# A change to a kernel

A Trainium2 kernel in raw Bass. Each change is traced through the code before it is run; then its result is given, and at the end why.

## The inputs

From the reference program:

~~~python
D_MODEL = 1024
BATCH = 1
SEQ = 256
DEPTH = 2
HEAD_DIM = 64
A_HEADS = D_MODEL // (4 * HEAD_DIM)
A_VDIM = 2 * HEAD_DIM
B_HEADS = D_MODEL // (2 * HEAD_DIM)
C_HEADS = D_MODEL // HEAD_DIM
Q_BLOCK = 128
N_GROUPS = 4
EXPERTS_PER_GROUP = 4
N_EXPERTS = N_GROUPS * EXPERTS_PER_GROUP
TOP_K = 2
D_EXPERT = D_MODEL
MOE_BLOCK = 128
EPS = 1e-6
N_EVEN = (DEPTH + 1) // 2
N_ODD = DEPTH // 2
kernel_name = 'hybrid_diff_stickbreak_fox_hmoe'
_drawn_inputs = setup_inputs
def setup_inputs(seed: int = 0) -> dict:
    key = jax.random.key(seed)
    ks = iter(jax.random.split(key, 32))
    nrm = lambda shape, scale: jax.random.normal(next(ks), shape, jnp.float32) * scale
    gain = lambda shape: 1.0 + nrm(shape, 0.02)
    d = D_MODEL
    return {
        'x': nrm((BATCH, SEQ, d), 1.0),
        'norm_mix_g': gain((DEPTH, d)),
        'norm_ffn_g': gain((DEPTH, d)),
        'ab_w_in': nrm((N_EVEN, d, 3 * d), d ** -0.5),
        'a_q_gain': gain((N_EVEN, HEAD_DIM)),
        'a_k_gain': gain((N_EVEN, HEAD_DIM)),
        'a_lam_q1': nrm((N_EVEN, HEAD_DIM), 0.1),
        'a_lam_k1': nrm((N_EVEN, HEAD_DIM), 0.1),
        'a_lam_q2': nrm((N_EVEN, HEAD_DIM), 0.1),
        'a_lam_k2': nrm((N_EVEN, HEAD_DIM), 0.1),
        'a_subln_g': gain((N_EVEN, A_VDIM)),
        'ab_w_out': nrm((N_EVEN, d, d), d ** -0.5),
        'c_w_in': nrm((N_ODD, d, 3 * d + C_HEADS), d ** -0.5),
        'c_b_f': jax.random.uniform(next(ks), (N_ODD, C_HEADS), jnp.float32, 2.0, 5.0),
        'c_q_gain': gain((N_ODD, HEAD_DIM)),
        'c_k_gain': gain((N_ODD, HEAD_DIM)),
        'c_w_out': nrm((N_ODD, d, d), d ** -0.5),
        'moe_w_group': nrm((DEPTH, d, N_GROUPS), d ** -0.5),
        'moe_b_group': nrm((DEPTH, N_GROUPS), 0.01),
        'moe_w_router': nrm((DEPTH, d, N_EXPERTS), d ** -0.5),
        'moe_b_router': nrm((DEPTH, N_EXPERTS), 0.01),
        'moe_w_gate': nrm((DEPTH, N_EXPERTS, d, D_EXPERT), d ** -0.5),
        'moe_w_up': nrm((DEPTH, N_EXPERTS, d, D_EXPERT), d ** -0.5),
        'moe_w_down': nrm((DEPTH, N_EXPERTS, D_EXPERT, d), D_EXPERT ** -0.5),
    }
def setup_inputs(seed=0):
    import zlib
    import numpy as np
    out = dict(_drawn_inputs(seed))
    spreads = {}
    factors = {'a_lam_k2': 3.506,
     'c_q_gain': 8.0,
     'c_k_gain': 5.213,
     'moe_b_group': 4.358,
     'moe_b_router': 5.781}
    for name, (base, spread) in spreads.items():
        noise = np.random.default_rng([zlib.crc32(name.encode()), seed]).standard_normal(out[name].shape)
        drawn = base * np.exp(spread * noise) if base else spread * noise
        out[name] = __import__('jax').numpy.asarray(drawn.astype(out[name].dtype))
    for name, factor in factors.items():
        out[name] = (out[name] * factor).astype(out[name].dtype)
    return out
~~~

## The kernel

This version passes the check below. Parts that the changes do not touch are left out, as marked.

~~~python
import math
from contextlib import ExitStack
import concourse.bass as bass
from concourse import mybir
F32 = mybir.dt.float32
F32R = mybir.dt.float32r
BF16 = mybir.dt.bfloat16
I32 = mybir.dt.int32
ALU = mybir.AluOpType
ACT = mybir.ActivationFunctionType
AX_X = mybir.AxisListType.X
P = 128
D = 1024
T = 256
NT = T // P
NC = D // P
HALF = D // 2
SUB = NC // 2
COLS = 512
UNITS = 6
UNIT = SUB * D
HD = 64
A_HEADS, B_HEADS, C_HEADS = 4, 8, 16
JOBS = 8
N_GROUPS, PER_GROUP = 4, 4
N_EXPERTS = N_GROUPS * PER_GROUP
NR = N_GROUPS + N_EXPERTS
RING = 11
SPARE = RING
OWN, OVER_QK, OVER_V, WOUT = range(UNITS, UNITS + 4)
QUAD = 4
QUAD_UNITS = QUAD * UNITS
LAPS = (12, 12)
SLOT_OF_UNIT = [slot for slots in LAPS for slot in range(slots)]
PLACES = [(slot, SLOT_OF_UNIT[:i].count(slot)) for i, slot in enumerate(SLOT_OF_UNIT)]
assert len(PLACES) == QUAD_UNITS and LAPS[0] == RING + 1
USES = [sum(1 for s, _ in PLACES if s == slot) for slot in range(RING + 1)]
SLOTS = 64
ROUNDS = T // SLOTS
EPS = 1e-6
NEG = -1e30
SW = 3 * P
LAYERS = 2
LAM_INIT = 0.8 - 0.6 * math.exp(-0.3 * 0)
STEPS = 2 * UNITS
SCALE = HD ** -0.5
ROOTS_EVEN = 5
BY_HALF = (0, 2, 1, 3)
EVEN_UNITS = [("norm", 0), ("norm", 4), ("v", 0), ("scaled", 8), ("plain", 12), ("v", HALF)]
ODD_UNITS = [("norm", 0), ("norm", 4), ("norm", 8), ("norm", 12), ("v", 0), ("v", HALF)]
PLAN = [EVEN_UNITS, ODD_UNITS]
SPREAD_FROM, SPREAD_TO, SPREAD_AT = (7, 9), (11, 11), (0, 2)
SCORED, ACROSS = 3, (1, 0)
class LayerSignals:
    def __init__(self, nc, ctx, layer, shared):
        def sem(name):
            return ctx.enter_context(nc.semaphore(f"{name}_{layer}"))
# ... lines 58 to 62 left out
        self.out_psum = shared["out_psum"]
        self.x_mixed = shared["x_mixed"]
# ... lines 65 to 69 left out
        self.o_ready = shared["o_ready"]
        self.scores_psum = shared["scores_psum"]
        self.exp_done = shared["exp_done"]
# ... lines 73 to 104 left out
            self.sub_spread = sem("sub_spread")
# ... lines 106 to 112 left out
def trunk(nc, x, norm_mix_g, norm_ffn_g, ab_w_in, a_q_gain, a_k_gain, a_lam_q1, a_lam_k1, a_lam_q2,
          a_lam_k2, a_subln_g, ab_w_out, c_w_in, c_b_f, c_q_gain, c_k_gain, c_w_out, moe_w_group,
          moe_b_group, moe_w_router, moe_b_router, moe_w_gate, moe_w_up, moe_w_down, out):
    with ExitStack() as ctx:
        def sb(name, shape, dt=F32):
            return ctx.enter_context(nc.sbuf_tensor(name, shape, dt))
        def sem(name):
            return ctx.enter_context(nc.semaphore(name))
        def rounded(name, shape, at):
            return nc.alloc_sbuf_tensor_at(name, shape, F32R, offset=at)
# ... lines 123 to 128 left out
        oT = hn[:, :, :].rearrange("p a (b t) -> p (a b) t", t=T)
# ... lines 130 to 170 left out
        def over_bias(name, n, at):
            return nc.alloc_sbuf_tensor_at(name, [96, n], BF16, offset=bias_at + at)
# ... lines 173 to 177 left out
        earlier = sb("earlier", [P, PER_GROUP, PER_GROUP])
# ... lines 179 to 227 left out
        bank = [ctx.enter_context(nc.psum_tensor(f"bank{i}", [P, COLS], F32)) for i in range(8)]
        ACC, GATE, UP, Y, MISC = bank[0:4], bank[4], bank[5], bank[6], bank[7]
        O_BANK, SUM_BANK = bank[6], bank[7]
        SUB_BANKS = [bank[7], bank[4]]
# ... lines 232 to 246 left out
        rest_out = sem("rest_out")
        wout_loaded = sem("wout_loaded")
        logits_psum = sem("logits_psum")
        parts_psum = sem("parts_psum")
        parts_ready = sem("parts_ready")
        rt_shift = sem("rt_shift")
        rt_exp = sem("rt_exp")
        rt_gap = sem("rt_gap")
        rt_gap_exp = sem("rt_gap_exp")
        chosen = sem("chosen")
        squares_summed = sem("squares_summed")
        slots_ready = sem("slots_ready")
        tokens_high = sem("tokens_high")
        tokens_low_made = sem("tokens_low_made")
        rank_psum = sem("rank_psum")
        shared = {name: sem(name) for name in (
            "squared", "rsq_in", "rsq_guess", "hn_ready", "w_high", "w_low",
            "out_psum", "x_mixed", "ht_psum", "ht_ready",
            "proj_psum", "proj_out", "o_psum", "o_ready", "scores_psum", "exp_done")}
        layers = []
        for i in range(LAYERS):
            layers.append(LayerSignals(nc, ctx, i, shared))
        CONSTS = 20
        FIRST_GAINS, GAINS, PARAMS = 16 * 2, 16 * 6, 16 * 13
        ROUTER, FORGET, WIN = 16 * 12, 16 * 9, 16 * 2
        w_in = [ab_w_in[0], c_w_in[0]]
        w_out = [ab_w_out[0], c_w_out[0]]
        norm_steps = [sum(2 for k, _ in units if k == "norm") for units in PLAN]
        SUBLN, SUB_AT = 4, JOBS - 2
        def is_b(layer, job):
            return layer == 0 and job >= A_HEADS
        def score_banks(layer, j):
            first = (2, 4, 0)[(j - A_HEADS) % 3] if is_b(layer, j) else 2 + 2 * (j % 2)
            return bank[first:first + 2]
        def rows(w):
            return w.rearrange("(h p s) n -> h p s n", h=2, s=SUB)
        def whole(layer, u):
            return layer == 0 and u == 0
        def split(layer, u):
            return u if layer == 0 else UNITS - 1 + u + 1
        def win_view(u):
            return ring[u][:, :].rearrange("p (c n) -> p c n", c=NC)
        def wout_view(h):
            return ring[WOUT + h][:, :].rearrange("p (c n) -> p c n", n=D)
        def expert_rhs(u, s, half):
            return ring[u][:, s * D + HALF * half:s * D + HALF * (half + 1)]
        def maps_before(layer, job):
            return job + max(0, job - A_HEADS) if layer == 0 else 2 * job
        def roots_before(layer, which):
            names = ("mix", "qk") + (("sub",) if layer == 0 else ()) + ("ffn0", "ffn1")
            return names.index(which) + 1 + ROOTS_EVEN * layer
        def squares_by(layer, which):
            counts = (("mix", NT if layer == 0 else 2 * NT), ("ffn0", 2), ("ffn1", 2))
            n = 3 * NT * layer
            for name, count in counts:
                n += count
                if name == which:
                    return n
        def scattered_all(quad, q):
            return quad * (4 * QUAD) + (4 * (QUAD - 1) + q + 1)
        def place(k, u):
            return PLACES[UNITS * k + u]
        def turns(quad, k):
            return quad * QUAD + k
        def used(s, quad, k, u):
            slot, lap = place(k, u)
            return s.unit_used[slot], quad * USES[slot] + (lap + 1)
        def spread_by(layer, j):
            groups, first = norm_steps[layer], SPREAD_FROM[layer]
            return min(groups, max(0, -(-groups * (j - first + 1) // (SPREAD_TO[layer] - first))))
        def spread(column, shape):
            return column.to_broadcast(shape)
        def by_chunk(normed, t, h, s):
            return normed[:, t, HALF * h:HALF * (h + 1)].rearrange("p (q s) -> p s q", s=SUB)[:, s, :]
        def gains(table, layer, h, n):
            g = table[:, layer, SUB * h:SUB * (h + 1)]
            return g.rearrange("p (c a) -> p c a", a=1).to_broadcast([P, SUB, n])
        def on_diagonal(maps):
            return maps[:, 0:SW].rearrange("p (b k) -> p b k", b=3)[:, 0:3:2, :]
        def map_cols(i):
            return slice(0, P) if i == 0 else slice(P, SW)
        block = ctx.enter_context(nc.Block())
        @block.sync
        def _(sp):
            for t in range(NT):
                sp.dma_start(x_sb[:, t, :], x[0, t * P:(t + 1) * P, :]).then_inc(x_loaded, 16)
            def load(dst, src, signal):
                sp.dma_start(dst, src).then_inc(signal, 16)
            def load_win(layer, u):
                for h in range(2):
                    sp.dma_start(win_view(u)[:, SUB * h:SUB * (h + 1), :],
                                 rows(w_in[layer])[h, :, :, COLS * u:COLS * (u + 1)]
                                 ).then_inc(layers[layer].unit_loaded[u], 16)
            def load_wout(layer):
                for h in range(2):
                    sp.dma_start(wout_view(h), w_out[layer].rearrange("(h c p) n -> h p c n", h=2,
                                                                      p=P)[h]
                                 ).then_inc(wout_loaded, 16)
            def load_unit(layer, slot, u, e):
                w = (moe_w_gate, moe_w_up, moe_w_down)[u // 2][layer]
                src = w[bass.ds(e, 1)].rearrange("e (h p s) n -> (e h) p (s n)", h=2, s=SUB)[u % 2]
                sp.dma_start(ring[slot][:, :], src).then_inc(layers[layer].unit_loaded[slot], 16)
            def load_gains(g, dst, i, signal):
                for h in range(2):
                    load(dst[:, i, SUB * h:SUB * (h + 1)],
                         g[i].rearrange("(h p s) -> h p s", h=2, s=SUB)[h], signal)
# ... lines 353 to 381 left out
            for layer in range(LAYERS):
# ... lines 383 to 387 left out
                load_unit(layer, OWN, OWN - UNITS, 1)
                sp.wait_ge(s.scores_psum, 2 * JOBS * (layer + 1))
                load_unit(layer, OVER_QK, OVER_QK - UNITS, 1)
                sp.wait_ge(s.o_ready, JOBS * layer + JOBS)
                load_unit(layer, OVER_V, OVER_V - UNITS, 1)
                sp.wait_ge(s.out_psum, 4 * layer + 4)
                for slot in (WOUT, WOUT + 1):
                    load_unit(layer, slot, slot - UNITS, 1)
# ... lines 396 to 421 left out
            for q in range(4):
# ... lines 423 to 427 left out
                sp.dma_start(out[0, t * P:(t + 1) * P, HALF * h:HALF * (h + 1)],
                             x_sb[:, t, HALF * h:HALF * (h + 1)]).then_inc(out_stored, 16)
            sp.wait_ge(out_stored, 64)
        @block.gpsimd
        def _(pool):
            steps = [0]
            def own(ins):
                steps[0] += 1
                ins.then_inc(pool_step, 1)
                pool.wait_ge(pool_step, steps[0])
            made_before = [0]
            def made(ins):
                made_before[0] += 1
                ins.then_inc(consts_made, 1)
                pool.wait_ge(consts_made, made_before[0])
            def select(out_ap, in_ap, pattern, cmp, base, mult, fill):
                return pool.affine_select(out=out_ap, in_=in_ap, pattern=pattern, compare_op=cmp,
                                          fill=fill, base=base, channel_multiplier=mult)
# ... lines 446 to 482 left out
        def _(act):
            act.preload_act_table_set("natural_log_exp_and_others")
            steps = [0]
            def own(ins):
                steps[0] += 1
                ins.then_inc(act_step, 1)
                act.wait_ge(act_step, steps[0])
            def sum_squares(s, t):
                act.activation(qk_flat[:, D * t:D * (t + 1)], x_sb[:, t, :], ACT.Square,
                               accum_out=ssq[:, t:t + 1]).then_inc(squares_summed, 1)
            def weights_high(layer, u):
                s = layers[layer]
                act.wait_ge(s.unit_loaded[u], WIN)
                if u >= 2:
                    act.wait_ge(s.proj_psum, STEPS * layer + 2 * (u - 1))
                for h in range(2):
                    part = slice(SUB * h, SUB * (h + 1))
                    act.activation(w_high[u % 2][:, part, :], win_view(u)[:, part, :],
                                   ACT.Copy).then_inc(s.w_high, 1)
            def root_guess(s, n, r, c0, c1, scale=1.0):
                act.wait_ge(s.rsq_in, n)
                own(act.activation(root_ln[0:r, c0:c1], root_x[0:r, c0:c1], ACT.Ln, scale=scale))
                act.activation(root_y[0:r, c0:c1], root_ln[0:r, c0:c1], ACT.Exp, scale=-0.5
                               ).then_inc(s.rsq_guess, 1)
            def slots_free(layer, j):
                s = layers[layer]
                if j >= 2 and is_b(layer, j - 2):
                    act.wait_ge(s.o_psum, JOBS * layer + j - 1)
                elif j >= 2:
                    act.wait_ge(s.t_psum, maps_before(layer, j - 1))
            def exponentials(layer, j):
                s = layers[layer]
                banks = score_banks(layer, j)
                if is_b(layer, j):
                    if j >= 2 and is_b(layer, j - 2):
                        act.wait_ge(s.t_psum, maps_before(layer, j - 1))
                    elif j >= 2:
                        act.wait_ge(s.o_psum, JOBS * layer + j - 1)
                    z = pT[:, 2 * (j % 2):2 * (j % 2) + 2, :]
                    for m in range(2):
                        act.wait_ge(s.scores_psum, 2 * JOBS * layer + 2 * j + m + 1)
                        last = act.activation(z[:, m, :], banks[m][:, 0:SW], ACT.Abs)
                    own(last)
# ... lines 526 to 528 left out
                for m in range(2):
# ... lines 530 to 534 left out
                    for i in range(NT):
                        k = 2 * m + i
                        last = act.activation(probs[:, slot, map_cols(i)], b[:, map_cols(i)], ACT.Exp,
                                              bias=nmax[:, j % 2, k:k + 1],
                                              accum_out=rsum[:, j % 2, k:k + 1])
                    last.then_inc(s.exp_done, 1)
            def second(layer, j):
                s = layers[layer]
                if is_b(layer, j):
                    slots_free(layer, j)
                    for m in range(2):
                        slot = 2 * (j % 2) + m
                        act.wait_ge(s.t_psum, maps_before(layer, j) + m + 1)
                        act.activation(probs[:, slot, :], score_banks(layer, j)[m][:, 0:SW], ACT.Exp
                                       ).then_inc(s.exp_done, 1)
                    return
                act.wait_ge(s.t_psum, maps_before(layer, j) + 1)
                if j >= 2:
                    act.wait_ge(s.o_psum, JOBS * layer + j - 1)
                act.activation(pT[:, 2 * (j % 2), :], bank[0][:, 0:SW], ACT.Copy).then_inc(s.pt_act, 1)
            def output(layer, j):
                s = layers[layer]
                act.wait_ge(s.o_psum, JOBS * layer + j + 1)
                act.activation(oT[:, j, :], O_BANK[:, 0:T], ACT.Copy).then_inc(s.o_ready, 1)
                if layer == 0 and j < A_HEADS:
                    act.wait_ge(s.o_ready, JOBS * layer + j + 1)
                    act.activation(o_squares[:, j, :], oT[:, j, :], ACT.Square
                                   ).then_inc(s.o_squared, 1)
            for layer in range(LAYERS):
# ... lines 564 to 609 left out
                for t in range(NT):
                    for h in range(2):
                        act.wait_ge(s.x_mixed, 4 * layer + 2 * t + h + 1)
                        act.activation(unread[2 * t + h],
                                       x_sb[:, t, HALF * h:HALF * (h + 1)], ACT.Square,
# ... lines 615 to 623 left out
                def leave_gathered(n):
                    act.wait_ge(s.gathered, n)
                    act.activation(gathered_sb, MISC[:, :], ACT.Copy).then_inc(s.gather_out, 1)
# ... lines 627 to 641 left out
                for q in (2, 3):
                    act.wait_ge(s.scattered, scattered_all(last_quad, q))
                    if layer + 1 == LAYERS:
                        act.activation(x_sb[:, 1, HALF * (q - 2):HALF * (q - 1)], ACC[q][:, :],
                                       ACT.Copy).then_inc(rest_out, 1)
                        continue
                    act.activation(qk_flat[:, HALF * q:HALF * (q + 1)], ACC[q][:, :], ACT.Square,
                                   accum_out=ssq[:, q:q + 1]).then_inc(squares_summed, 1)
                for q in range(2 if layer + 1 < LAYERS else 0):
                    act.wait_ge(s.moe_out, q + 1)
                    act.activation(qk_flat[:, HALF * q:HALF * (q + 1)],
                                   x_sb[:, 0, HALF * q:HALF * (q + 1)], ACT.Square,
                                   accum_out=ssq[:, q:q + 1]).then_inc(squares_summed, 1)
        @block.vector
        def _(dve):
            steps = [0]
            def own(ins):
                steps[0] += 1
                ins.then_inc(dve_step, 1)
                dve.wait_ge(dve_step, steps[0])
            ts, tt, stt = nc.vector.tensor_scalar, nc.vector.tensor_tensor, nc.vector.scalar_tensor_tensor
            def root_in(s, src, r, c0, c1, count):
                ts(root_x[0:r, c0:c1], src, 1.0 / count, EPS, ALU.mult, ALU.add).then_inc(s.rsq_in, 1)
            def root_out(s, n, r, c0, c1):
                xs, ys, tmp = root_x[0:r, c0:c1], root_y[0:r, c0:c1], root_t[0:r, c0:c1]
                dve.wait_ge(s.rsq_guess, n)
                own(stt(tmp, xs, -0.5, ys, ALU.mult, ALU.mult))
                own(tt(tmp, tmp, ys, ALU.mult))
                return stt(ys, tmp, 1.5, ys, ALU.add, ALU.mult)
            def root(s, n, src, r, c0, c1, count):
                root_in(s, src, r, c0, c1, count)
                return root_out(s, n, r, c0, c1)
            def leave_transposed(layer, n, table, groups, first_bank):
                s = layers[layer]
                for g in groups:
                    t, h = g // 2, g % 2
                    place_of_g = g if n else BY_HALF.index(g)
                    dve.wait_ge(s.ht_psum, 8 * layer + 4 * n + place_of_g + 1)
                    tt(hT[:, SUB * h:SUB * (h + 1), P * t:P * (t + 1)],
                       bank[first_bank + g][:, :].rearrange("p (c t) -> p c t", c=SUB),
                       gains(table, layer, h, P), ALU.mult).then_inc(s.ht_ready, 1)
            def mix_norm(layer):
                s = layers[layer]
                dve.wait_ge(squares_summed, squares_by(layer, "mix"))
                if layer == 0:
                    own(root(s, roots_before(layer, "mix"), ssq[:, 0:NT], P, 0, NT, D))
                else:
                    xs, ys, tmp = root_x[:, 0:NT], root_y[:, 0:NT], root_t[:, 0:NT]
                    halves = ssq[:, :].rearrange("p (t h) -> p h t", h=2)
                    stt(xs, halves[:, 0, :], D * EPS, halves[:, 1, :], ALU.add, ALU.add
                        ).then_inc(s.rsq_in, 1)
                    dve.wait_ge(s.rsq_guess, roots_before(layer, "mix"))
                    own(stt(tmp, xs, -0.5 / D, ys, ALU.mult, ALU.mult))
                    own(tt(tmp, tmp, ys, ALU.mult))
                    own(stt(ys, tmp, 1.5, ys, ALU.add, ALU.mult))
                for t in range(NT):
                    ts(rooted[:, t, :], x_sb[:, t, :], root_y[:, t:t + 1], None, ALU.mult
                       ).then_inc(s.hn_ready, 1)
                dve.wait_ge(first_gains, FIRST_GAINS)
                if layer > 0:
                    dve.wait_ge(gains_loaded, GAINS)
                leave_transposed(layer, 0, gain_mix, BY_HALF, 2)
            def mixed_and_normed(layer):
                s = layers[layer]
                def add(q):
                    dve.wait_ge(s.out_psum, 4 * layer + q + 1)
                    xq = x_sb[:, q // 2, HALF * (q % 2):HALF * (q % 2 + 1)]
                    tt(xq, bank[2 + q][:, :], xq, ALU.add).then_inc(s.x_mixed, 1)
                def norm(t):
                    xs, ys, tmp = root_x[:, t:t + 1], root_y[:, t:t + 1], root_t[:, t:t + 1]
                    dve.wait_ge(squares_summed, squares_by(layer, f"ffn{t}"))
                    stt(xs, ssq[:, 2 * t:2 * t + 1], D * EPS, ssq[:, 2 * t + 1:2 * t + 2], ALU.add,
                        ALU.add).then_inc(s.rsq_in, 1)
                    dve.wait_ge(s.rsq_guess, roots_before(layer, f"ffn{t}"))
                    own(stt(tmp, xs, -0.5 / D, ys, ALU.mult, ALU.mult))
                    own(tt(tmp, tmp, ys, ALU.mult))
                    stt(ys, tmp, 1.5, ys, ALU.add, ALU.mult).then_inc(s.hn_ready, 1)
                dve.wait_ge(gains_loaded, GAINS)
                add(0)
                add(1)
                norm(0)
                add(2)
                leave_transposed(layer, 1, gain_ffn, (0, 1), 0)
                nc.vector.tensor_reduce(
                    sum_parts, ident[:, :].rearrange("p (j n) -> p n j", j=4)[:, 0:NR, :], AX_X, ALU.add)
                add(3)
                leave_transposed(layer, 1, gain_ffn, (2, 3), 0)
                dve.wait_ge(parts_psum, NT * (layer + 1))
                nc.vector.tensor_copy(parts[:, P:T], GATE[:, 0:P]).then_inc(parts_ready, 1)
                norm(1)
            def make_tables():
                dve.wait_ge(params_loaded, PARAMS)
                dve.wait_ge(consts_made, CONSTS)
                tt(earlier[:, :, :], desc4[:, :].rearrange("p (a j) -> p a j", a=1).to_broadcast(
                    [P, PER_GROUP, PER_GROUP]),
                   desc4[:, :].rearrange("p (e a) -> p e a", a=1).to_broadcast([P, PER_GROUP, PER_GROUP]),
                   ALU.is_gt)
                own(ts(g_qk[:, :, 0:1], g_qk[:, :, 0:1], SCALE, None, ALU.mult))
                own(ts(g_sub[:, :], g_sub[:, :], 1.0 - LAM_INIT, None, ALU.mult))
                for m in range(2):
                    last = tt(lam_prod[:, m, :], lam_in[:, 2 * m, :], lam_in[:, 2 * m + 1, :], ALU.mult)
# ... lines 743 to 751 left out
            def first(layer, j):
# ... lines 753 to 755 left out
                for m in range(2):
                    slot = 2 * (j % 2) + m
                    dve.wait_ge(s.scores_psum, 2 * JOBS * layer + 2 * j + m + 1)
                    for i in range(NT):
                        k = 2 * m + i
# ... lines 761 to 765 left out
            def second(layer, j):
                s = layers[layer]
                slot = 2 * (j % 2)
                if is_b(layer, j):
# ... lines 770 to 777 left out
                    return
                dve.wait_ge(s.exp_done, 2 * JOBS * layer + 2 * j + 2)
                own(nc.vector.reciprocal(rinv[:, j % 2, :], rsum[:, j % 2, :]))
                if layer == 0:
# ... lines 782 to 797 left out
            def third(layer, j):
                s = layers[layer]
                if layer == 0:
                    return
                dve.wait_ge(s.t_psum, maps_before(layer, j) + 2)
                if j >= 2:
                    dve.wait_ge(s.o_psum, JOBS * layer + j - 1)
                nc.vector.tensor_copy(pT[:, 2 * (j % 2) + 1, :], bank[1][:, 0:SW]).then_inc(s.pt_dve, 1)
            def tokens_low(layer):
                for h in range(2):
                    part = slice(SUB * h, SUB * (h + 1))
                    dve.wait_ge(tokens_high, 2 * layer + h + 1)
                    tt(h_low[:, part, :], hT[:, part, :], h_high[:, part, :].bitcast(F32),
                       ALU.subtract).then_inc(tokens_low_made, 1)
            def weights_low(layer, u):
                s = layers[layer]
                for h in range(2):
                    part = slice(SUB * h, SUB * (h + 1))
                    dve.wait_ge(s.w_high, 2 * split(layer, u) + h - 1)
                    tt(w_low[u][:, part, :], win_view(u)[:, part, :],
                       w_high[u % 2][:, part, :].bitcast(F32), ALU.subtract).then_inc(s.w_low, 1)
# ... lines 819 to 839 left out
            def first_of(row_max, values, out_ap):
                own(tt(rt[:, 3], values, spread(row_max, [P, NT, 4]), ALU.is_equal))
                d = desc4[:, :].rearrange("p (a k) -> p a k", a=1).to_broadcast([P, NT, 4])
                own(tt(rt[:, 4], rt[:, 3], d, ALU.mult))
                own(nc.vector.tensor_reduce(rt[:, 5, :, 0:1], rt[:, 4], AX_X, ALU.max))
                own(tt(out_ap, d, spread(rt[:, 5, :, 0:1], [P, NT, 4]), ALU.is_equal))
# ... lines 846 to 864 left out
                def pairs(k):
                    return beats[:, k].rearrange("p t (e j) -> p t e j", e=PER_GROUP)
# ... lines 867 to 923 left out
            def make_take(layer, n):
                for t in range(NT):
                    last = ts(take[:, t, :], slot_id[:, 0, :],
                              slot_of[:, t, bass.ds(n, 1)], root_y[:, t:t + 1],
                              ALU.is_equal, ALU.mult)
                last.then_inc(layers[layer].take_ready, 1)
            def make_give(layer, n):
                for t in range(NT):
                    last = ts(give[:, t, :], slot_id[:, :, :].rearrange("p a b -> p (a b)"),
                              slot_of[:, t, bass.ds(n, 1)], weight_of[:, t, bass.ds(n, 1)],
                              ALU.is_equal, ALU.mult)
                last.then_inc(layers[layer].give_ready, 1)
            def leave_tokens(layer, n):
                g = gain_ffn[:, layer, :].rearrange("p (h s a) -> p s h a", h=2, a=1)
                dve.wait_ge(layers[layer].xt_psum, n)
                tt(xT, MISC[:, :].rearrange("p (s h t) -> p s h t", s=SUB, h=2),
                   g.to_broadcast([P, SUB, 2, SLOTS]), ALU.mult).then_inc(layers[layer].xt_ready, 1)
# ... lines 941 to 943 left out
            for layer in range(LAYERS):
# ... lines 945 to 951 left out
                for j in range(STEPS):
# ... lines 953 to 986 left out
                    if kind == "scaled":
                        ts(dst, bank[j % 2][:, :], SCALE, None, ALU.mult).then_inc(s.proj_out, 1)
                    else:
                        nc.vector.tensor_copy(dst, bank[j % 2][:, :]).then_inc(s.proj_out, 1)
                    if to_split and j == 0:
                        weights_low(layer, to_split)
# ... lines 993 to 1000 left out
                for i in range(JOBS + 2):
# ... lines 1002 to 1012 left out
                    if layer == 0 and i == SUB_AT + 2:
                        for g in range(2):
                            dve.wait_ge(s.sub_spread, g + 1)
                            o2 = oT[:, 2 * g:2 * g + 2, :].rearrange("p a b -> p (a b)")
                            stt(o2, o2, g_sub[:, :], SUB_BANKS[g][:, :], ALU.mult, ALU.mult
# ... lines 1018 to 1054 left out
        def _(pe):
            mm = nc.tensor.matmul
            def tokens_across(layer, n, groups, first_bank):
                s = layers[layer]
                for g in groups:
                    t, h = g // 2, g % 2
                    if n == 0:
                        pe.wait_ge(s.hn_ready, 4 * layer + t + 1)
                    else:
                        pe.wait_ge(s.x_mixed, 4 * layer + g + 1)
                    for c in range(SUB):
                        last = nc.tensor.transpose(bank[first_bank + g][:, P * c:P * (c + 1)],
                                                   by_chunk((rooted, x_sb)[n], t, h, c), ident[:, :])
                    last.then_inc(s.ht_psum, 1)
            def unread_products(b, source, count):
                for _ in range(count):
                    mm(b[:, :], ident[:, :], source, start=True, stop=True)
            def scores(layer, j):
                s = layers[layer]
                banks = score_banks(layer, j)
                if layer == 0:
                    cq, ck = (j, A_HEADS + j) if j < A_HEADS else (4 + j, 8 + j)
                else:
                    cq, ck = j, JOBS + j
                if is_b(layer, j) and j == A_HEADS + 2:
                    pe.wait_ge(s.pt_act, A_HEADS)
                elif is_b(layer, j) and j > A_HEADS + 2:
                    pe.wait_ge(s.exp_done, 2 * JOBS * layer + 2 * (j - 2))
                elif j >= 2:
                    pe.wait_ge(s.exp_done, 2 * JOBS * layer + 2 * (j - 1))
                if is_b(layer, j):
                    for m in range(2):
                        r = slice(HD * m, HD * (m + 1))
                        mm(banks[m][:, 0:T], qkT[r, ck, 0:P], qkT[r, cq, 0:T], start=True,
                           stop=False, skip_group_check=True)
                    for m in range(2):
                        r = slice(HD * m, HD * (m + 1))
                        mm(banks[m][:, T:SW], qkT[r, ck, P:T], qkT[r, cq, P:T], start=False,
                           stop=False, skip_group_check=True).then_inc(s.scores_psum, 1)
                    return
                for m in range(2):
                    if layer == 0:
                        mm(banks[m][:, 0:SW], ident_bf[:, :], bias_a[:, j, :], start=True, stop=False,
                           skip_group_check=True)
                        continue
                    head = sel_head[:, 2 * j + m:2 * j + m + 1]
                    mm(banks[m][:, 0:SW], head.to_broadcast([96, P]), cum_neg[:, :], start=True,
                       stop=False, skip_group_check=True)
                    mm(on_diagonal(banks[m]), ident_bf[:, :], on_diagonal(mask_causal), start=False,
                       stop=False, skip_group_check=True)
                for i in range(NT):
                    for m in range(2):
                        r = slice(HD * m, HD * (m + 1))
                        last = mm(banks[m][:, map_cols(i)], qkT[r, cq, P * i:P * (i + 1)],
                                  qkT[r, ck, 0:P * (i + 1)], start=False, stop=(i == NT - 1),
                                  skip_group_check=True)
                        if i == NT - 1:
                            last.then_inc(s.scores_psum, 1)
            def across(layer, j):
                s = layers[layer]
                n = maps_before(layer, j)
                for m in range(maps_before(layer, j + 1) - n):
                    slot = 2 * (j % 2) + m
                    pe.wait_ge(s.p_ready, n + m + 1)
                    if is_b(layer, j):
                        b, soft = score_banks(layer, j)[m], pT[:, slot, :]
                        mm(b[:, 0:SW], neg_from[:, :], soft, start=False, stop=False,
                           skip_group_check=True)
                        mm(b[:, P:T], neg_ones[:, :], soft[:, T:SW], start=False, stop=False,
                           skip_group_check=True)
                        mm(on_diagonal(b), ident_bf[:, :], on_diagonal(mask_strict), start=False,
                           stop=True, skip_group_check=True).then_inc(s.t_psum, 1)
                        continue
                    if j >= 1:
                        pe.wait_ge(s.pt_dve if m else s.pt_act, j)
                    for k in range(3):
                        last = nc.tensor.transpose(bank[m][:, P * k:P * (k + 1)],
                                                   probs[:, slot, P * k:P * (k + 1)], ident[:, :])
                    last.then_inc(s.t_psum, 1)
            def weighted_values(layer, j):
                s = layers[layer]
                if is_b(layer, j):
                    pe.wait_ge(s.exp_done, 2 * JOBS * layer + 2 * j + 2)
                else:
                    pe.wait_ge(s.pt_act, j + 1)
                    if layer == 1:
                        pe.wait_ge(s.pt_dve, j + 1)
                if j >= 1:
                    pe.wait_ge(s.o_ready, JOBS * layer + j)
                source = probs if is_b(layer, j) else pT
                slot = 2 * (j % 2)
                if layer == 0 and j < A_HEADS:
                    heads = [(slice(0, P), P * j, P)]
                else:
                    at = HALF + P * (j - A_HEADS) if layer == 0 else P * j
                    heads = [(slice(HD * m, HD * (m + 1)), at + HD * m, HD) for m in range(2)]
                for k in range(NT):
                    for m, (r, col, n) in enumerate(heads):
                        w = source[:, slot + m, 0:T] if k == 0 else source[:, slot + m, T:SW]
                        last = mm(O_BANK[r, P * k:T], v_sb[:, k, col:col + n], w, start=(k == 0),
                                  stop=(k == NT - 1), skip_group_check=True)
                last.then_inc(s.o_psum, 1)
            def sub_sums(s):
                pe.wait_ge(s.o_squared, SUBLN)
                for j in range(SUBLN):
                    last = mm(SUM_BANK[32 * j:32 * (j + 1), 0:T], slide_all[:, 31:63],
                              o_squares[:, j, :], start=True, stop=True, skip_group_check=True)
                last.then_inc(s.o_sumsq, 1)
            def sub_spread(s):
                pe.wait_ge(s.root_done, 2)
                for g in range(2):
                    for c in range(2):
                        h = 32 * (2 * g + c)
                        last = mm(SUB_BANKS[g][:, T * c:T * (c + 1)],
                                  ident[:, h:h + 1].to_broadcast([P, P]), root_y[:, :],
                                  start=(c == 0), stop=True, skip_group_check=True)
                    last.then_inc(s.sub_spread, 1)
            pe.wait_ge(consts_made, 1)
            for layer in range(LAYERS):
# ... lines 1174 to 1192 left out
                def spread_roots(g0, g1):
                    for g in range(g0, g1):
                        if g >= 4:
                            pe.wait_ge(s.root_applied, g - 3)
                        for c in range(2):
                            for m in range(2):
                                k = 2 * (2 * g + c) + m
                                last = mm(bank[2 + g % 4][HD * m:HD * (m + 1), T * c:T * (c + 1)],
                                          sel_head[:, k:k + 1].to_broadcast([96, HD]),
                                          root_parts[:, :], start=True, stop=True)
                        last.then_inc(s.root_spread, 1)
                def sums(j):
                    pe.wait_ge(s.squared, norm_steps[0] * layer + j)
                    for half in range(2):
                        c = 2 * (j - 1) + half
                        last = mm(SUM_BANK[0:96, 0:T], slide[:, 30 - 2 * c:126 - 2 * c],
                                  squares[(j - 1) % 2][:, T * half:T * (half + 1)],
                                  start=(c == 0), stop=(c == 2 * normed - 1))
                    last.then_inc(s.sumsq_psum, 1)
                def first_scores():
                    if layer == 1:
                        pe.wait_ge(s.cum_ready, 1)
                    else:
                        pe.wait_ge(tables_made, A_HEADS)
                    pe.wait_ge(s.root_applied, normed)
                    scores(layer, 0)
                    scores(layer, 1)
                for j in range(STEPS):
# ... lines 1221 to 1233 left out
                    for n, (w, x_part) in enumerate(products):
# ... lines 1235 to 1238 left out
                        if j == normed and n == 1:
                            sums(j)
                        if n == SPREAD_AT[layer]:
                            if spread_by(layer, j):
                                pe.wait_ge(s.root_done, 1)
                            spread_roots(spread_by(layer, j - 1), spread_by(layer, j))
                        if (j, n) == (STEPS - 1, 0):
                            first_scores()
                        if (j, n) == (STEPS - 1, 2):
                            scores(layer, 2)
                            if ACROSS[layer]:
                                pe.wait_ge(s.proj_out, STEPS * layer + STEPS - 1)
                                across(layer, 0)
                        final = n == len(products) - 1
                        for half in range(1 if kind == "v" else 2):
                            for c in range(NC):
                                if kind == "v":
                                    t = j % 2
                                    last = mm(bank[j % 2][:, :], x_part[:, c, P * t:P * (t + 1)],
                                              w[:, c, :], start=(n == 0 and c == 0),
                                              stop=(final and c == NC - 1))
                                    continue
                                col = P * (2 * (j % 2) + half)
                                if whole(layer, u) and c == SUB and half == 0 and j == 0:
                                    pe.wait_ge(s.ht_ready, 8 * layer + 4)
                                last = mm(bank[j % 2][:, T * half:T * (half + 1)],
                                          w[:, c, col:col + P], x_part[:, c, :],
                                          start=(n == 0 and half == 0 and c == 0),
                                          stop=(final and c == NC - 1), skip_group_check=True)
                    last.then_inc(s.proj_psum, 1)
                    if 1 <= j < normed:
                        sums(j)
                pe.wait_ge(s.proj_out, STEPS * layer + STEPS)
                for i in range(JOBS + 2):
                    if SCORED <= i + 1 < JOBS:
                        scores(layer, i + 1)
                    if i >= 2:
                        weighted_values(layer, i - 2)
                    if layer == 0 and i == SUB_AT:
                        sub_sums(s)
                    if 1 + ACROSS[layer] <= i < JOBS + 1:
                        across(layer, i - 1)
                    if layer == 0 and i == SUB_AT + 2:
                        sub_spread(s)
                if layer == 0:
                    pe.wait_ge(s.sub_applied, 2)
                pe.wait_ge(wout_loaded, 32 * (layer + 1))
                pe.wait_ge(s.o_ready, JOBS * layer + JOBS)
                pe.wait_ge(s.exp_done, 2 * JOBS * layer + 2 * JOBS)
                for q in range(4):
                    t, h = q // 2, q % 2
                    for c in range(NC):
                        last = mm(bank[2 + q][:, :], oT[:, c, P * t:P * (t + 1)],
                                  wout_view(c // SUB)[:, c % SUB, HALF * h:HALF * (h + 1)], start=(c == 0),
                                  stop=(c == NC - 1))
                    last.then_inc(s.out_psum, 1)
                    if q == 2:
                        tokens_across(layer, 1, (0, 1), 0)
                if layer == 0:
                    pe.wait_ge(router_loaded, ROUTER)
                def logit_parts(b, t):
                    for h in range(2):
                        pe.wait_ge(s.ht_ready, 8 * layer + 4 + 2 * t + h + 1)
                        for j in range(SUB):
                            c = SUB * h + j
                            at = NR * (NC * layer + c)
                            last = mm(b[32 * j:32 * (j + 1), 0:P], router[:, at:at + 32],
                                      hT[:, c, P * t:P * (t + 1)], start=(h == 0), stop=(h == 1),
                                      skip_group_check=True)
                    last.then_inc(parts_psum, 1)
                def residual(q):
                    mm(ACC[q][:, :], ident[:, :], x_sb[:, q // 2, HALF * (q % 2):HALF * (q % 2 + 1)],
                       start=True, stop=False, skip_group_check=True)
                tokens_across(layer, 1, (2,), 0)
                logit_parts(MISC, 0)
                tokens_across(layer, 1, (3,), 0)
                residual(0)
                logit_parts(GATE, 1)
                residual(1)
                pe.wait_ge(parts_ready, NT * (layer + 1))
                for t in range(NT):
                    last = mm(Y[:, COLS - NR * (t + 1):COLS - NR * t], parts[:, P * t:P * (t + 1)],
                              sum_parts, start=True, stop=True)
                last.then_inc(logits_psum, 1)
                residual(2)
                unread_products(UP, x_sb[:, 0, 0:COLS], 1)
                pe.wait_ge(chosen, layer + 1)
                ranks = [(0, [(before_bf, 0)]), (1, [(ones_bf, 0), (before_bf, 1)]),
                         (2, [(ones_bf, 0), (ones_bf, 1)])]
                for k, terms in ranks:
                    for n, (w, t) in enumerate(terms):
                        last = mm(Y[:, N_EXPERTS * k:N_EXPERTS * (k + 1)], w[:, :], chosen_bf[:, t, :],
                                  start=(n == 0), stop=(n == len(terms) - 1))
                last.then_inc(rank_psum, 1)
                residual(3)
                def gather(n):
                    pe.wait_ge(s.take_ready, n)
                    for t in range(NT):
                        for h in range(2):
                            last = mm(MISC[SLOTS * h:SLOTS * (h + 1), :], take[:, t, :],
                                      x_sb[:, t, HALF * h:HALF * (h + 1)],
                                      start=(t == 0), stop=(t == NT - 1))
                    last.then_inc(s.gathered, 1)
                def tokens_out(n):
                    pe.wait_ge(s.gather_out, n)
                    for c in range(SUB):
                        part = gathered_sb.rearrange("p (q s) -> p s q", s=SUB)[:, c, :]
                        last = nc.tensor.transpose(MISC[:, P * c:P * (c + 1)], part, ident[:, :])
                    last.then_inc(s.xt_psum, 1)
                def two_halves(b, left, quad, turn, units):
                    for h, u in enumerate(units):
                        slot, lap = place(turn, u)
                        pe.wait_ge(s.unit_loaded[slot], quad * (USES[slot] * 16)
                                   + ((WIN if slot < UNITS else 0) + 16 * (lap + 1)))
                        for k in range(SUB):
                            for half in range(2):
                                last = mm(b[SLOTS * half:SLOTS * (half + 1), :], left(h, k),
                                          expert_rhs(slot, k, half), start=(h == 0 and k == 0),
                                          stop=(h == 1 and k == SUB - 1))
                        last.then_inc(s.unit_used[slot], 1)
                def scatter(count, k):
                    pe.wait_ge(s.giveT_ready, count)
                    pe.wait_ge(s.y_out, count)
                    for t in range(NT):
                        for half in range(2):
                            r = slice(SLOTS * half, SLOTS * (half + 1))
                            mm(ACC[2 * t + half][:, :], giveT[k % 2][r, P * t:P * (t + 1)],
                               y[r, :], start=False, stop=False, skip_group_check=True
                               ).then_inc(s.scattered, 1)
# ... lines 1368 to 1401 left out
INPUTS = ["x", "norm_mix_g", "norm_ffn_g", "ab_w_in", "a_q_gain", "a_k_gain", "a_lam_q1", "a_lam_k1",
# ... lines 1403 to 1405 left out
def kernel(**inputs):
# ... lines 1407 to 1411 left out
    for name in INPUTS:
        a = np.ascontiguousarray(inputs[name])
        arrays[f"in_{name}"] = a
        args.append(nc.dram_tensor(f"in_{name}", a.shape, mybir.dt.from_np(a.dtype),
                                   kind="ExternalInput").ap())
    args.append(nc.dram_tensor("out_0", (1, T, D), F32, kind="ExternalOutput").ap())
# ... lines 1418 to 1421 left out
~~~

## The check

Each version is built for the chip and then run in the instruction-level simulator with its race detector on. The run must end, and the outputs must be finite and agree with the reference within bounds. A version can fail by a data race, a semaphore race, a deadlock, NaN or inf, wrong values, a read of memory that it has not written, or a refusal by the build. The simulator fills memory that was never written with NaN and refuses most reads of bytes that still belong to an earlier tile.

## Change 1, to the kernel above

~~~diff
--- before.py
+++ after.py
@@ -278,6 +278,8 @@
         def score_banks(layer, j):
             first = (2, 4, 0)[(j - A_HEADS) % 3] if is_b(layer, j) else 2 + 2 * (j % 2)
             return bank[first:first + 2]
+        def out_bank(layer, q):
+            return bank[(4, 5, 2, 3)[q] if layer == 0 else 2 + q]
         def rows(w):
             return w.rearrange("(h p s) n -> h p s n", h=2, s=SUB)
         def whole(layer, u):
@@ -706,7 +708,7 @@
                 def add(q):
                     dve.wait_ge(s.out_psum, 4 * layer + q + 1)
                     xq = x_sb[:, q // 2, HALF * (q % 2):HALF * (q % 2 + 1)]
-                    tt(xq, bank[2 + q][:, :], xq, ALU.add).then_inc(s.x_mixed, 1)
+                    tt(xq, out_bank(layer, q)[:, :], xq, ALU.add).then_inc(s.x_mixed, 1)
                 def norm(t):
                     xs, ys, tmp = root_x[:, t:t + 1], root_y[:, t:t + 1], root_t[:, t:t + 1]
                     dve.wait_ge(squares_summed, squares_by(layer, f"ffn{t}"))
@@ -1269,29 +1271,43 @@
                     if 1 <= j < normed:
                         sums(j)
                 pe.wait_ge(s.proj_out, STEPS * layer + STEPS)
-                for i in range(JOBS + 2):
+                chunks = (4, 5, 0, 1, 2, 3, 6, 7) if layer == 0 else tuple(range(NC))
+                def out_products(q, n0, n1):
+                    t, h = q // 2, q % 2
+                    for n in range(n0, n1):
+                        c = chunks[n]
+                        last = mm(out_bank(layer, q)[:, :], oT[:, c, P * t:P * (t + 1)],
+                                  wout_view(c // SUB)[:, c % SUB, HALF * h:HALF * (h + 1)], start=(n == 0),
+                                  stop=(n == NC - 1))
+                    if n1 == NC:
+                        last.then_inc(s.out_psum, 1)
+                for i in range(JOBS):
                     if SCORED <= i + 1 < JOBS:
                         scores(layer, i + 1)
                     if i >= 2:
                         weighted_values(layer, i - 2)
                     if layer == 0 and i == SUB_AT:
                         sub_sums(s)
-                    if 1 + ACROSS[layer] <= i < JOBS + 1:
+                    if 1 + ACROSS[layer] <= i:
                         across(layer, i - 1)
-                    if layer == 0 and i == SUB_AT + 2:
-                        sub_spread(s)
+                if layer == 0:
+                    sub_spread(s)
+                across(layer, JOBS - 1)
+                pe.wait_ge(wout_loaded, 32 * (layer + 1))
+                pe.wait_ge(s.o_ready, JOBS * layer + JOBS - 2)
+                pe.wait_ge(s.exp_done, 2 * JOBS * layer + 2 * (JOBS - 1))
+                out_products(0, 0, 2)
+                weighted_values(layer, JOBS - 2)
                 if layer == 0:
                     pe.wait_ge(s.sub_applied, 2)
-                pe.wait_ge(wout_loaded, 32 * (layer + 1))
+                out_products(0, 2, NC - 2)
+                weighted_values(layer, JOBS - 1)
+                out_products(0, NC - 2, NC - 1)
                 pe.wait_ge(s.o_ready, JOBS * layer + JOBS)
                 pe.wait_ge(s.exp_done, 2 * JOBS * layer + 2 * JOBS)
-                for q in range(4):
-                    t, h = q // 2, q % 2
-                    for c in range(NC):
-                        last = mm(bank[2 + q][:, :], oT[:, c, P * t:P * (t + 1)],
-                                  wout_view(c // SUB)[:, c % SUB, HALF * h:HALF * (h + 1)], start=(c == 0),
-                                  stop=(c == NC - 1))
-                    last.then_inc(s.out_psum, 1)
+                out_products(0, NC - 1, NC)
+                for q in range(1, 4):
+                    out_products(q, 0, NC)
                     if q == 2:
                         tokens_across(layer, 1, (0, 1), 0)
                 if layer == 0:
~~~

### Trace

**Step 1. The diff, hunk by hunk.**
- New helper `out_bank(layer, q)`: banks 4, 5, 2, 3 for q = 0..3 in layer 0, and 2, 3, 4, 5 in layer 1.
- `add(q)` on VectorE reads `out_bank(layer, q)` and still waits `out_psum` 4*layer+q+1.
- TensorE: new `chunks` order (4, 5, 0, 1, 2, 3, 6, 7 in layer 0) and new `out_products(q, n0, n1)`. It reads `oT` and the `wout_view` slots, writes `out_bank`, and increments `out_psum` when n1 == 8.
- The job loop ends at i = 7. `sub_spread` (banks 7 and 4) now precedes `across(layer, 7)`.
- The output product for q = 0 is split into n = 0..1, 2..5, 6 and 7, interleaved with `weighted_values` 6 and 7 (bank 6). The `sub_applied` wait now sits after the first piece, and the `wout_loaded` wait moves up.

**Step 2. Are the `oT` chunks ready at each piece?** Layer 0:
- Piece 0..1 reads chunks 4 and 5. `o_ready >= 6` covers `output(0..5)`, since ScalarE's increments for these jobs arrive in order.
- Piece 2..5 reads chunks 0..3 after `sub_applied >= 2`, so the scaled values are there.
- Piece 6 reads chunk 6. `weighted_values(0, 7)` has waited `o_ready >= 7`.
- Piece 7 reads chunk 7 after `o_ready >= 8`.

Layer 1 takes the chunks in order 0..7. It waits `o_ready >= 14` before 0 and 1, and `weighted_values` 7 waits 15 before chunk 6. Chunks 2..5 are covered by 14. The data operands are ready everywhere.

**Step 3. Score banks against output banks.** In layer 0, `score_banks` gives job 5 `(2, 4, 0)[1]` = 4, so banks 4 and 5; job 6 gets 0 and 1; job 7 gets 2 and 3. The first piece writes bank 4, and `exp_done >= 14` covers jobs 0..6, job 5 included. Banks 2 and 3 are written for q = 2 and 3, after `exp_done >= 16`. In layer 1, job 6 uses banks 2 and 3 and job 7 uses 4 and 5. Piece one writes bank 2 behind `exp_done >= 16+14`, so job 6 has been read, and q = 2, 3 come after 32. The score traffic does not collide.

**Step 4. Later users of the permuted banks in layer 0.**
- `tokens_across` for g = 2 writes bank 2 after `x_mixed >= 3`, by which time `add(2)` has read bank 2. g = 3 writes bank 3 after `x_mixed >= 4`, behind `add(3)`.
- `logit_parts(GATE, 1)` writes bank 4 after `ht_ready >= 7`, which VectorE raises after `add(0)`.
- `unread_products(UP, ...)` writes bank 5 after `parts_ready >= 2`, behind every add.

These close. Where ScalarE's `unread` targets lie is left out.

**Step 5. Can the reordered waits form a cycle?** `sub_spread` waits `root_done >= 2` before `across(0, 7)`. The VectorE lines that raise it (in 1002 to 1012) are left out. The root needs `o_sumsq` from `sub_sums` at i = 6, already issued. Whether VectorE places the root behind something that needs `across(0, 7)` cannot be seen; nothing printed shows such a dependency.

**Step 6. The other user of bank 4.** `SUB_BANKS = [bank[7], bank[4]]`. `sub_spread` for g = 1 writes `SUB_BANKS[1][:, T * c:T * (c + 1)]` for c = 0, 1, which is all 512 columns of bank 4, and then increments `s.sub_spread` to 2. VectorE reads it:

`dve.wait_ge(s.sub_spread, g + 1)` then `stt(o2, o2, g_sub[:, :], SUB_BANKS[g][:, :], ALU.mult, ALU.mult`

for g = 0 (bank 7) and g = 1 (bank 4, all columns, all partitions). The end of that statement is left out. TensorE's only wait named for it is `pe.wait_ge(s.sub_applied, 2)`.

TensorE's new order in layer 0 is:
1. `sub_spread(s)`: bank 4 filled.
2. `across(0, 7)`: banks 2 and 3.
3. waits `wout_loaded >= 32`, `o_ready >= 6`, `exp_done >= 14`.
4. `out_products(0, 0, 2)`: n = 0, c = 4, `start=True`, `mm(out_bank(0, 0)...)`, which is bank 4, all 512 columns. Then n = 1, c = 5, into the same bank.
5. `weighted_values(0, 6)`.
6. `pe.wait_ge(s.sub_applied, 2)`.

The write of item 4 comes before the wait of item 6. In the old code `sub_applied >= 2` stood ahead of every output product.

**Step 7. Does another wait order the read before item 4?**
- `across(0, 7)` waits `p_ready` up to 12. Could VectorE raise 12 only after applying the spread? In the passing code `across(0, 7)` ran before `sub_spread`, so a `p_ready` of 12 that depended on the spread would have hung. It is therefore raised without the spread.
- `o_ready >= 6` and `exp_done >= 14` were both waited by the old `weighted_values(0, 6)`, also ahead of `sub_spread`. By the same argument neither depends on the apply.
- `wout_loaded >= 32` comes from SP's DMAs of the output weights into ring slots. The waits ahead of `load_wout` are left out; the printed lines name no link from it to `sub_applied`. The apply touches `oT`, `g_sub` and PSUM, not the ring slots of the output weights.

No printed wait puts VectorE's bank 4 read ahead of the two products.

**Step 8. What the machine does.** VectorE's g = 1 apply starts no earlier than `sub_spread` = 2 and runs after the g = 0 apply of 512 columns. TensorE has six matmuls of `across(0, 7)` and then writes bank 4 in the same four quadrants. The Trainium skill's PSUM page states that a TensorE write and a VectorE read of one bank and quadrant at once raise a collision error, with no arbitration in hardware. Even without overlap in time, the `start=True` product may replace the spread roots first, and `oT` for heads 2 and 3 would be scaled by output sums. The two accesses stay unordered however the timing falls, and the race detector examines them.

**Step 9. The same question for bank 7.** The g = 0 spread in bank 7 is next overwritten by `logit_parts(MISC, 0)`, after `sub_applied >= 2`. In layer 1 there is no spread, so the early piece there has no such reader. The fault is confined to bank 4 in layer 0.

**Step 10. Weighing.** Chunk readiness, the score banks and the later bank reuse close on printed waits. What remains is the bank shared by `SUB_BANKS[1]` and `out_bank(0, 0)`, written before the only wait that covers its reader. Wrong values could follow from it, but the unordered pair is met first. A hang at the moved `root_done` wait is possible only through unseen lines. The forecast is a data race on PSUM bank 4 between VectorE's apply and TensorE's first output products.

Verdict before the run: it fails with a data race (chance of passing: 4 in 100).

### Result

The version failed with a data race.

~~~text
PsumBankConflict: PSUM bank conflict (core 0): PE WRITE(bank4) and the earlier DVE READ(bank4) both use PSUM bank 4, partitions 0-31, and nothing orders them: the earlier instruction is DVE instruction #125 and engine PE is only synchronized with DVE instructions through #123.
Prior Instruction I-1376 : DVE TensorScalarPtr wait:S[sub_spread_0]>=2 out=[dt.float32@hn_set+512:[[2048, 128], [1, 512]]] in=[dt.float32@hn_set+512:[[2048, 128], [1, 512]], dt.float32@g_sub_set:[[1, 128], [1, 1]], dt.float32@bank4_set:[[512, 128], [1, 512]]] op0=AluOpType.mult reverse0=False op1=AluOpType.mult reverse1=False apply_transpose=False is_tensor_scalar_addr=False is_scalar_tensor_tensor=True is_tensor_tensor_scan=False negate_second_output=False  update:S[sub_applied_0]++1
Current Instruction I-3019 :  PE Matmult wait:S[exp_done]>=14 out=[dt.float32@bank4_set:[[512, 128], [1, 512]]] in=[dt.float32@ring10_set:[[4096, 128], [1, 512]], dt.float32@hn_set+1024:[[2048, 128], [1, 128]]] start_tensor_calc=True stop_tensor_calc=False tile_size=(128, 128) tile_position=(0, 0) 
~~~

## Trying a fix

Step 6 found this fault: DVE #125, which updates `sub_applied_0`, reads bank 4, while the PE matmul with `exp_done` >= 14 writes it, synchronized only through #123. The early piece needs a bank outside `SUB_BANKS`; bank 5 keeps it ahead of the wait.

~~~diff
--- before.py
+++ after.py
@@ -280,5 +280,5 @@
             return bank[first:first + 2]
         def out_bank(layer, q):
-            return bank[(4, 5, 2, 3)[q] if layer == 0 else 2 + q]
+            return bank[(5, 4, 2, 3)[q] if layer == 0 else 2 + q]
         def rows(w):
             return w.rearrange("(h p s) n -> h p s n", h=2, s=SUB)
~~~

Bank 5 last held job 5's scores, covered by `exp_done` >= 14; bank 4 is first written for q = 1, after `sub_applied` >= 2. `add` follows through `out_bank`, and GATE and UP are reused only after every add. No count changes. The left-out targets of `unread` and waits of layer 1, where `across(1, 7)` now precedes `weighted_values(1, 6)`, could still hide a second fault; a pass is likely. Chance of passing: 85 in 100.

The patched version passed the check.

The pass confirms that moving the early piece to bank 5 removes the fault, and that layer 1, where `across(1, 7)` now precedes `weighted_values(1, 6)`, ends without a hang; the patched version was not run on a chip. This cures the fault and adds no wait. It keeps all of the change except the order of banks 4 and 5. Moving the `sub_applied` wait ahead of the first piece would serve too, but would give up that piece's overlap.

## Why change 1 failed

The rule that decides the case is that a write to a PSUM bank must be ordered after every earlier read that another engine makes of the same quadrants of that bank; operands that are ready do not supply that order. The message names the unordered pair, and the code shows the missing wait. Before the change, the `sub_applied` wait stood ahead of every output product, and these used banks 2 to 5. A chip is exposed too (not run).

The trace in hindsight. Steps 6 and 7 decided it, and both hold. Step 5 rested on left-out VectorE lines (where the root stands); the patched version keeps the same order and completes, so that doubt is settled for the simulator. Step 4 and the try left the targets of ScalarE's `unread` open, since those lines are left out; the patched version ran with the race detector on and met no conflict there. Step 7 left the link from `wout_loaded` to `sub_applied` open; the message shows that no wait ahead of the first product supplied one. Step 8's wrong scaling of heads 2 and 3 was not observed, since the run stopped at the unordered pair.

To carry over. When part of an accumulation is moved ahead of a wait, check that wait for the PSUM bank being written as well as for the operands being read: list every earlier reader of the bank under its other names (`bank[4]`, `GATE`, `SUB_BANKS[1]`).
